# A change to a kernel

A Trainium2 kernel in raw Bass. Each change is traced through the code before it is run; then its result is given, and at the end why.

## The inputs

From the reference program:

~~~python
D_MODEL = 1024
BATCH = 1
SEQ = 256
DEPTH = 2
GRID_W = 64
CTX_LEN = 256
N_MIXERS = 2
N_HYENA = (DEPTH + N_MIXERS - 1) // N_MIXERS
N_MLSTM = DEPTH // N_MIXERS
N_SUB = 3
N_MOD = 3 * N_SUB
D_FF = 2816
NORM_EPS = 1e-6
POS_BASE = 10000.0
HY_ORDER = 2
HY_SHORT = 3
HY_EMB = 33
HY_BANDS = (HY_EMB - 1) // 2
HY_FILT_HIDDEN = 64
HY_DECAY_SLOW = -math.log(1e-2) / 1.5
HY_DECAY_FAST = -math.log(1e-2) / 0.3
ML_INNER = 2 * D_MODEL
ML_HEADS = 4
ML_HEAD_DIM = ML_INNER // ML_HEADS
ML_QKV_BLOCK = 4
ML_CONV = 3
ML_CHUNK = 64
ML_NORM_EPS = 1e-5
ML_FGATE_BIAS_LO = 3.0
ML_FGATE_BIAS_HI = 6.0
kernel_name = 'hyena_mlstm_macaron_dit'
~~~

The reference program's inputs, by name, type and shape:

~~~text
x: float32 [1, 256, 1024]
c: float32 [1, 1024]
ctx: float32 [1, 256, 1024]
c_ctx: float32 [1024]
ada_w: float32 [2, 1024, 9216]
ada_b: float32 [2, 9216]
norm_g: float32 [2, 3, 1024]
final_g: float32 [1024]
ffn_w_in: float32 [2, 2, 1024, 5632]
ffn_w_out: float32 [2, 2, 2816, 1024]
hy_w_in: float32 [1, 1024, 3072]
hy_b_in: float32 [1, 3072]
hy_conv_w: float32 [1, 3, 3072]
hy_conv_b: float32 [1, 3072]
hy_f_w1: float32 [1, 33, 64]
hy_f_b1: float32 [1, 64]
hy_f_w2: float32 [1, 64, 64]
hy_f_b2: float32 [1, 64]
hy_f_w3: float32 [1, 64, 4096]
hy_f_b3: float32 [1, 4096]
hy_f_freq: float32 [1, 2, 64]
hy_log_decay: float32 [1, 2, 2, 1024]
hy_skip: float32 [1, 2, 1024]
hy_w_out: float32 [1, 1024, 1024]
hy_b_out: float32 [1, 1024]
ml_w_up: float32 [1, 1024, 4096]
ml_conv_w: float32 [1, 3, 2048]
ml_conv_b: float32 [1, 2048]
ml_w_q: float32 [1, 512, 4, 4]
ml_w_k: float32 [1, 512, 4, 4]
ml_w_v: float32 [1, 512, 4, 4]
ml_w_gate: float32 [1, 6144, 16]
ml_b_gate: float32 [1, 16]
ml_norm_g: float32 [1, 2048]
ml_skip: float32 [1, 2048]
ml_w_down: float32 [1, 2048, 1024]
~~~

## The kernel

This version passes the check below. Parts that the changes do not touch are left out, as marked.

~~~python
import math
from contextlib import ExitStack
import numpy as np
import concourse.bass as bass
from concourse import mybir
F32 = mybir.dt.float32
F32R = mybir.dt.float32r
ALU = mybir.AluOpType
ACT = mybir.ActivationFunctionType
P = 128
D = 1024
KT = D // P
CTX = 256
LAT = 256
TOK = CTX + LAT
# ... lines 16 to 22 left out
HEADS = 4
DH = INNER // HEADS
# ... lines 25 to 34 left out
ALLC, CTXC, LATC = slice(0, TOK), slice(0, CTX), slice(CTX, TOK)
SEQS = ((slice(0, CTX), 0), (slice(CTX, TOK), 1))
# ... lines 37 to 39 left out
def column_places():
    at, n = {}, 0
    for name, k in (("norm_g", 48), ("final_g", 8), ("hy_b_in", 24), ("hy_conv_w", 72), ("hy_conv_b", 24),
# ... lines 43 to 45 left out
                    ("neg_t", 2), ("tap_mask", 2), ("one", 1), ("cond_sel", 2), ("gate_sel", 16), ("warm", 1)):
# ... lines 47 to 49 left out
def build(nc, dram):
    at, n_vec = column_places()
    with ExitStack() as ctx:
        place = [-(-nc.sbuf_base // 64) * 64]
        def fixed(name, shape, dt=F32):
            n = int(np.prod(shape[1:])) * 4
            t = nc.alloc_sbuf_tensor_at(name, shape, dt, offset=place[0])
            place[0] += -(-n // 32) * 32
            return t
        def over(name, shape, offset, dt=F32):
            return nc.alloc_sbuf_tensor_at(name, shape, dt, offset=offset)
        def sem(name):
            return ctx.enter_context(nc.semaphore(name))
        h = fixed("h", [P, KT, TOK])
        act_at = place[0]
        act_hi = fixed("act_hi", [P, KT, TOK], F32R)
        act_lo = fixed("act_lo", [P, KT, TOK], F32R)
        w_raw = fixed("w_raw", [P, 2, BLK])
        w_hi_at = place[0]
        w_hi = fixed("w_hi", [P, 2, BLK], F32R)
        w_lo_at = place[0]
        w_lo = fixed("w_lo", [P, 2, BLK], F32R)
        ada_at = place[0]
        ada_raw = fixed("ada_raw", [P, 2, 4, 512])
        scr_at = place[0]
        scratch = fixed("scratch", [P, 24, TOK])
        tmp_at = place[0]
        place[0] += 8192
        kst_at = place[0]
        place[0] += 32768
        vec = fixed("vec", [P, n_vec])
        mods = fixed("mods", [P, 144, 2])
        mod_cols = mods[:].rearrange("p a b -> p (a b)")
        coef_a = fixed("coef_a", [P, NSUB, KT, 2])
        coef_g = fixed("coef_g", [P, NSUB, KT, 2])
        ident = fixed("ident", [P, P])
        ones = fixed("ones", [P, P])
# ... lines 87 to 92 stand in the diff
        hidden = scratch
        silu_g = over("silu_g", [P, 2, TOK], tmp_at)
        ada_part = over("ada_part", [P, 512], tmp_at + 4096)
        cond_bc = over("cond_bc", [P, 2, D], ada_at)
        ada_w = over("ada_w", [P, 2, D], ada_at + 8192)
        ada_prod = over("ada_prod", [P, D], scr_at + FT * TOK * 4)
        nrm = scr_at + 32768
        tn = over("tn", [P, 4, TOK], nrm)
        sq = over("sq", [P, 2, TOK], nrm + 8192)
        diag = over("diag", [P, 4, P], nrm + 12288)
        sq_sum = over("sq_sum", [P, TOK], nrm + 14336)
        w3aug = over("w3aug", [P, 2, 2, 512], scr_at)
# ... lines 105 to 114 left out
        hsq = over("hsq", [P, 3, 2, TOK], act_at + 12288)
# ... lines 116 to 124 left out
        dft_h = over("dft_h", [P, 2, 2, P], ada_at + 8192)
        dft_i = over("dft_i", [P, 2, 2, 256], ada_at + 10240)
# ... lines 127 to 132 left out
        w4 = over("w4", [P, 3, IT, 4], kst_at + 24576)
        v_tok = over("v_tok", [P, 4, INNER], kst_at)
        score = over("score", [P, HEADS, 2, TOK], scr_at)
        xs = over("xs", [P, IT, LAT], scr_at + 16384)
        xc_head = over("xc_head", [P, HT, TOK], scr_at + 32768)
        q_head = over("q_head", [P, HT, LAT], scr_at + 40960)
        xc = over("xc", [P, 2, TOK], scr_at + 45056)
        bd = over("bd", [P, 2, HT, 3, P], ada_at)
        zs = over("zs", [P, IT, LAT], scr_at + 32768)
        row_i = over("row_i", [P, 2, TOK], tmp_at)
        row_f = over("row_f", [P, 2, TOK], tmp_at + 4096)
        row_c = over("row_c", [P, 2, TOK], ada_at)
# ... lines 145 to 152 stand in the diff
        pt = over("pt", [P, 2, 4, P], tmp_at + 4096)
        acols = cond_pad[:].rearrange("p k c -> p (k c)")
        ym = over("ym", [P, IT, LAT], scr_at)
        out_sb = over("out_sb", [P, KT, LAT], scr_at)
        ps = ctx.enter_context(nc.psum_tensor("ps", [P, 8, 512], F32))
        s_const, s_tok, s_pos = sem("const_loaded"), sem("tokens_loaded"), sem("pos_loaded")
        s_mlp, s_fdft = sem("mlp_loaded"), sem("filter_dft_loaded")
        s_w3 = [sem(f"w3_loaded{u}") for u in range(4)]
        s_decay = [sem(f"decay_loaded{u}") for u in range(4)]
        s_dft, s_bdt, s_mask, s_out = sem("dft_loaded"), sem("gate_w_loaded"), sem("mask_loaded"), sem("out_stored")
        w_loaded = [sem("w_loaded0"), sem("w_loaded1")]
        w_hi_done, w_lo_done, w_used = sem("w_hi_done"), sem("w_lo_done"), sem("w_used")
# ... lines 165 to 180 left out
        pad_zero, pad_ready, conv_step = sem("pad_zero"), sem("pad_ready"), sem("conv_step")
# ... lines 182 to 190 left out
        v_done, v_evac, gates_out = sem("v_done"), sem("v_evac"), sem("gates_out")
        sc_done, sc_evac, z_evac = sem("sc_done"), sem("sc_evac"), sem("z_evac")
        sel_done, row_act, row_dve = sem("sel_done"), sem("row_act"), sem("row_dve")
# ... lines 194 to 211 left out
        def tap_bank(u, t):
            return 6 if u == 3 else 2 * t
        def spreads(n):
            return n + max(0, min(n, 5) - 2)
        def rb_bank(n):
            return 6 if n else 4
        def head_bank(hd):
            return 6 if hd else 5
        def turn_bank(st):
            return 4 if st == 1 else 6
        def inv_bank(st):
# ... lines 223 to 230 stand in the diff
             "taps2_0", "im1", "re1", "sums1", "taps2_1",
             "im2", "re2", "sums2", "taps3_0",
             "taps3_1", "sums3", "im3", "re3"])}
        ACT_F = {s: i + 1 for i, s in enumerate(
            ["sin0", "decay0", "window0_0", "window0_1", "sin1",
             "decay1", "window1_0", "squares0", "im0", "window1_1", "re0",
             "decay2", "window2_0", "squares1", "im1", "window2_1", "re1", "hsq0", "hsq1",
             "decay3", "window3_0", "squares2", "hsq2", "im2", "hsq3", "re2", "window3_1",
             "squares3", "im3", "re3", "std"])}
        DVE_F = {s: i + 1 for i, s in enumerate(
            ["ones_row"] + [f"arg{g}_{k}" for g in range(2) for k in range(7)]
# ... lines 242 to 247 left out
        R = slice(0, HEADS)
        block = ctx.enter_context(nc.Block())
        @block.sync
        def _(sp):
# ... lines 252 to 267 left out
            def decay_rates(u):
                if u >= 2:
                    sp.wait_ge(f_act, ACT_F[f"window{u - 2}_1"])
                sp.dma_start(edecay[:, u % 2].rearrange("p d c -> p (d c)"),
                             dram["log_decay"][u].to_broadcast([P, 1024])).then_inc(s_decay[u], 16)
# ... lines 273 to 277 left out
            sp.dma_start(ones[:], dram["ones"]).then_inc(s_const, 16)
            sp.dma_start(ident[:], dram["ident"]).then_inc(s_const, 16)
# ... lines 280 to 301 left out
            sp.dma_start(mask[:], dram["mask"]).then_inc(s_mask, 16)
# ... lines 303 to 319 left out
        def _(pool):
# ... lines 321 to 326 left out
            pool.dma_start(cond_bc[:].rearrange("p c k -> p (c k)"),
                           dram["cond_rows"].to_broadcast([P, 2 * D])).then_inc(cond_loaded, 16)
# ... lines 329 to 341 left out
            for it in range(8):
                hd, jt = it // 2, it % 2
                now, rest = slice(CTX + jt * P, CTX + jt * P + P), slice(CTX + P, TOK)
                pool.wait_ge(sc_evac, hd + 1)
                if jt == 0:
                    pool.tensor_copy(h[:, it, P:CTX], score[:, hd, jt, rest])
                else:
                    pool.memset(h[:, it, 0:P], 0.0)
                pool.tensor_tensor(h[:, it, jt * P:jt * P + P], score[:, hd, jt, now], mask[:, 1],
                                   ALU.mult).then_inc(masked, 1)
                pool.wait_ge(masked, 2 * it + 1)
                if jt == 0:
                    pool.memset(score[:, hd, jt, rest], 0.0)
                pool.tensor_tensor(score[:, hd, jt, now], score[:, hd, jt, now], mask[:, 0], ALU.mult).then_inc(masked, 1)
        @block.scalar
        def _(act):
            def split_w(g, i=0):
# ... lines 359 to 363 left out
                act.activation(w_hi[:, g % 2, :], w_raw[:, g % 2, :], ACT.Copy).then_inc(w_hi_done, 1)
            def squares(n, cols):
                act.activation(col("warm"), col("one"), ACT.Sqrt)
# ... lines 367 to 379 left out
            def root(n, cols):
                w = (cols.stop - cols.start) // P
                act.wait_ge(ss_done, n + 1)
                act.activation(cols4[:, 0, 0:w], ss_col(n, 0, w), ACT.Sqrt, bias=col("eps_norm")).then_inc(std_ready, 1)
# ... lines 384 to 403 left out
            def ffn_in(f, cols, first_out):
# ... lines 405 to 417 left out
                if f > 0:
                    act.activation(col("warm"), col("one"), ACT.Silu)
                step(0)
                p0 = 1
                if f == 0:
# ... lines 423 to 427 left out
                    act.activation(rnorm[:].rearrange("p o c -> p (o c)"), ps[:, 5, 16:32], ACT.Sqrt,
                                   bias=col("eps_filt")).then_inc(f_act, 1)
# ... lines 430 to 433 left out
            def out_proj(o, cols, src, first_ready):
                g0, nb = OUT_BLOCKS[o], OUT_N[o]
                def split_in(b, i=0):
# ... lines 437 to 445 left out
                    act.activation(act_hi[:, s:s + 2, cols], src(b, i), ACT.Copy).then_inc(in_hi, 1)
# ... lines 447 to 464 left out
            act.activation(cond_pad[:, :, 0:2], col("cond", 0, 16).rearrange("p (k c) -> p k c", c=2),
# ... lines 466 to 470 left out
            def decay(u):
                act.wait_ge(s_decay[u], 16)
                e = edecay[:, u % 2]
                act.activation(e, e, ACT.Exp).then_inc(f_act, 1)
            def windows(u, t):
# ... lines 476 to 480 left out
                for dr in range(2):
                    last = act.activation(window3[:, t, dr] if u == 3 else window[:, dr, t], edecay[:, u % 2, dr],
                                          ACT.Exp, scale=col("neg_t", t))
                last.then_inc(f_act, 1)
            def ada_copy(q):
# ... lines 486 to 488 left out
                act.activation(ada_part[:], ps[:, 4, :], ACT.Copy).then_inc(ada_evac, 1)
# ... lines 490 to 497 left out
            def spectrum_odd(u, part):
                act.wait_ge(f_pe, PE_F[f"{('re', 'im')[part]}{u}"])
                act.activation(kst[:, u // 2, 2 * part + 1, u % 2 * 512:u % 2 * 512 + 512], ps[:, spectrum_banks(u, part)[1], :],
                               ACT.Copy).then_inc(f_act, 1)
# ... lines 502 to 532 left out
            act.activation(col("warm"), col("one"), ACT.Sqrt)
# ... lines 534 to 548 left out
            def hy_in(j, i=0):
                for t in range(2):
                    tile = 2 * j + t
                    if tile == 0:
                        act.wait_ge(pad_zero, 1)
# ... lines 554 to 562 left out
            def turned_in(st):
# ... lines 564 to 566 left out
                act.activation(zt[:, st % 2], ps[:, turn_bank(st):turn_bank(st) + 2, :], ACT.Copy).then_inc(t_evac, 1)
# ... lines 568 to 577 left out
            for st in range(8):
# ... lines 579 to 583 left out
                act.activation(zf[:, (st + 1) % 2].rearrange("p (a t) n -> p a t n", t=2)[:, :, 1], ps[:, 2:4, :],
                               ACT.Copy).then_inc(odd_ready, 1)
# ... lines 586 to 597 left out
            def head_matrix(hd):
                act.wait_ge(m_done, hd + 1)
                act.activation(bd[:, hd % 2, :, 0, :], ps[:, head_bank(hd), :].rearrange("p (a c) -> p a c", a=HT),
                               ACT.Copy).then_inc(m_evac, 1)
            head_matrix(0)
            act.activation(col("warm"), col("one"), ACT.Silu)
            for j in range(8):
                for t in range(2):
                    tile = 2 * j + t
                    if tile == 0:
                        act.wait_ge(pad_zero, 2)
# ... lines 609 to 612 left out
                    act.activation(pad[:, t, :, 1:257],
                                   ps[:, 2 * (j % 2) + t, :].rearrange("p (s n) -> p s n", s=2),
                                   ACT.Copy).then_inc(xm_ready, 1)
# ... lines 616 to 626 left out
                    act.activation(xc_head[:, tile % HT, :], xc[:, t, :], ACT.Silu).then_inc(xc_ready, 1)
                for t in range(2):
                    tile = 2 * j + t
                    act.wait_ge(q_done, tile + 1)
                    act.activation(q_head[:, tile % HT, :], ps[:, 4 + t, 0:LAT], ACT.Copy).then_inc(q_evac, 1)
                for t in range(2):
                    tile = 2 * j + t
                    act.wait_ge(v_done, tile + 1)
                    act.activation(v_tok[:, :, tile * P:tile * P + P],
                                   ps[:, 6, :].rearrange("p (a c) -> p a c", a=4), ACT.Copy).then_inc(v_evac, 1)
                if j == 7:
                    split_w(G_MLUP + 10)
# ... lines 639 to 645 stand in the diff
                    act.activation(score[:, j // 2], ps[:, 4:6, :], ACT.Copy, scale=DH ** -0.5).then_inc(sc_evac, 1)
            act.wait_ge(xs_done, IT)
            def z_step(z, split=True):
                act.wait_ge(w_used, G_MLUP + 9 + z)
                src = ps[:, 0:2, LATC] if z == 0 else ps[:, 2 + z % 2, :].rearrange("p (t n) -> p t n", t=2)
                act.activation(zs[:, 2 * z:2 * z + 2, :], src, ACT.Silu).then_inc(z_evac, 1)
                if split:
                    split_w(G_MLUP + 10 + z)
            z_step(0, split=False)
            act.wait_ge(row_dve, ROW["abs"])
            act.activation(row_c[R], row_c[R], ACT.Exp, scale=-1.0).then_inc(row_act, 1)
            split_w(G_MLUP + 11)
            act.wait_ge(row_act, 1)
# ... lines 659 to 667 stand in the diff
            act.wait_ge(rcol_ready, 1)
            def weights(it):
                hd, jt = it // 2, it % 2
                act.wait_ge(bc_done, hd + 1)
                if it >= 2:
                    act.wait_ge(pt_done, it - 1)
                for dr in range(2):
                    c = (dr * 2 + jt) * HEADS + hd
                    act.activation(pd[it % 2][:, dr, :], ps[:, 4 + dr, :], ACT.Exp,
                                   bias=acols[:, c:c + 1]).then_inc(a_exp, 1)
            def values(it):
                act.wait_ge(pv_done, it + 1)
                hd = it // 2
                act.activation(ht[it % 2][:, 2 * hd:2 * hd + 2], ps[:, 7 - 7 * (it % 2), :].rearrange("p (a n) -> p a n", a=2),
                               ACT.Copy).then_inc(pv_evac, 1)
            def deviation(g):
                act.wait_ge(stat_done, 8 * (g + 1))
                act.activation(acols[:, 152 + 4 * g:156 + 4 * g],
                               acols[:, 64 + 8 * g:72 + 8 * g].rearrange("p (a b) -> p a b", b=2)[:, :, 1],
                               ACT.Sqrt, bias=col("eps_ml")).then_inc(hn_std, 1)
            def normalize(g):
                act.wait_ge(hn_ready, 2 * g + 2)
                for it in range(4 * g, 4 * g + 4):
                    act.wait_ge(pv_evac, it + 1)
                    hv = ht[it % 2][:, it // 2 * 2:it // 2 * 2 + 2]
                    act.activation(hv, hv, ACT.Identity, scale=acols[:, 160 + it:161 + it],
                                   bias=acols[:, 176 + it:177 + it]).then_inc(hn_norm, 1)
            def turned(it):
# ... lines 696 to 698 left out
                act.activation(pt[:, it % 2], ps[:, 6 - 5 * (it % 2), :].rearrange("p (a c) -> p a c", a=4),
                               ACT.Copy).then_inc(pt_evac, 1)
# ... lines 701 to 732 left out
        def _(dve):
            def split_w(g, i=0):
# ... lines 735 to 737 left out
                dve.tensor_tensor(w_lo[:, g % 2, :], w_raw[:, g % 2, :], w_hi[:, g % 2, :].bitcast(F32),
                                  ALU.subtract).then_inc(w_lo_done, 1)
            def split_first(g):
# ... lines 741 to 743 left out
                c = slice(0, 1536)
                dve.tensor_tensor(w_lo[:, g % 2, c], w_raw[:, g % 2, c], w_hi[:, g % 2, c].bitcast(F32),
                                  ALU.subtract).then_inc(w_lo_part, 1)
            def split_last(g):
                c = slice(1536, 2048)
                dve.tensor_tensor(w_lo[:, g % 2, c], w_raw[:, g % 2, c], w_hi[:, g % 2, c].bitcast(F32),
                                  ALU.subtract).then_inc(w_lo_done, 1)
            def ada_bias(q):
                dve.wait_ge(ada_cols, q + 1)
                b = vec[:, bass.ds(at["ada_b"] + 4 * q, 4)].rearrange("p (a b) -> p a b", b=1)
                dve.tensor_tensor(mods[:, bass.ds(4 * q, 4), :], ps[:, 5, 0:8].rearrange("p (a b) -> p a b", b=2),
                                  b.to_broadcast([P, 4, 2]), ALU.add).then_inc(ada_mods, 1)
            def ada_tile(c, i=0, per=4):
# ... lines 757 to 760 left out
                for cd in range(2):
                    dve.scalar_tensor_tensor(ada_w[:, s] if cd else ada_prod[:], ada_w[:, s], 1.0, cond_bc[:, cd],
                                             ALU.mult, ALU.mult,
                                             accum_out=mod_cols[:, bass.ds(2 * (ADA_FIRST + c) + cd + 2 * per * i, 1)]
                                             ).then_inc(adaw_used, 1)
            def biased(t, n):
                m = mods[:, t:t + n, :]
                b = col("ada_b", t, n).rearrange("p (a b) -> p a b", b=1).to_broadcast([P, n, 2])
                return dve.tensor_tensor(m, m, b, ALU.add)
            def scales(n):
# ... lines 771 to 776 left out
                g = col("norm_g", 8 * n, 8).rearrange("p (a b) -> p a b", b=1).to_broadcast([P, KT, 2])
                dve.scalar_tensor_tensor(coef_a[:, n], mods[:, 24 * n + 8:24 * n + 16, :], 1.0, g,
                                         ALU.add, ALU.mult).then_inc(coef_a_ready, 1)
            def gates(n):
# ... lines 781 to 783 left out
                dve.tensor_scalar(coef_g[:, n], mods[:, 24 * n + 16:24 * n + 24, :], 1.0 if n % 3 == 1 else 0.5,
                                  None, ALU.mult).then_inc(coef_g_ready, 1)
# ... lines 786 to 791 left out
            def rms_diag(n, cols):
# ... lines 793 to 796 left out
                for t in range(0, w, 2 if 2 <= n <= 4 else w):
                    e = t + 2 if 2 <= n <= 4 else w
                    dve.tensor_tensor(diag[:, t:e, :],
                                      ident[:].rearrange("p (a c) -> p a c", a=1).to_broadcast([P, e - t, P]),
                                      cols4[:, 1, t:e].rearrange("p (t a) -> p t a", a=1).to_broadcast([P, e - t, P]),
                                      ALU.mult).then_inc(diag_ready, 1)
            def scaled(n, cols, final=False):
# ... lines 804 to 807 left out
                def lo(k):
# ... lines 809 to 811 left out
                    for c, cd in SEQS:
                        if c.start >= cols.start:
                            last = dve.scalar_tensor_tensor(act_lo[:, k, c], tn[:, k % 4, c],
                                                            mods[:, 24 * n + k, cd:cd + 1],
                                                            act_hi[:, k, c].bitcast(F32), ALU.add, ALU.subtract)
                    last.then_inc(u_ready, 1)
                for k in range(KT):
                    if final:
                        dve.scalar_tensor_tensor(out_sb[:, k, :], h[:, k, cols], col("final_g", k),
                                                 ps[:, rb[cols.start], cols],
                                                 ALU.mult, ALU.mult).then_inc(out_ready, 1)
# ... lines 823 to 825 left out
                    for c, cd in SEQS:
                        if c.start >= cols.start:
                            if k == 0 and c == LATC and 2 <= n <= 4:
                                dve.wait_ge(rb_ready, spreads(n) + 2)
                            last = dve.scalar_tensor_tensor(tn[:, k % 4, c], h[:, k, c], coef_a[:, n, k, cd:cd + 1],
                                                            ps[:, rb[c.start], c], ALU.mult, ALU.mult)
# ... lines 832 to 846 left out
            def ffn_in(f, cols, first_out, c0=0, n_ada=0, between=()):
                g0 = G_FFN[f]
                def step(p, i=0, ada=False):
# ... lines 850 to 857 left out
                    dve.tensor_tensor(hidden[:, bass.ds(2 * p + 2 * i, 2), cols], silu_g[:, :, cols],
                                      ps[:, 2:4, cols], ALU.mult).then_inc(mul_done, 1)
# ... lines 860 to 879 left out
            def out_proj(o, cols):
                g0, nb = OUT_BLOCKS[o], OUT_N[o]
                def split_in(b, src, i=0):
                    dve.wait_ge(in_hi, IN_BEFORE[o] + b + 1 + 2 * i)
                    s = 2 * (b % 2)
                    dve.tensor_tensor(act_lo[:, s:s + 2, cols], src(b, i), act_hi[:, s:s + 2, cols].bitcast(F32),
                                      ALU.subtract).then_inc(in_lo, 1)
# ... lines 887 to 899 left out
                def rest(c0=None):
# ... lines 901 to 916 left out
                    for m in range(KT):
                        dve.wait_ge(y_done, 8 * o + m + 1)
                        for c, cd in SEQS:
                            if c.start >= cols.start:
                                last = dve.scalar_tensor_tensor(h[:, m, c], ps[:, m, c], coef_g[:, o, m, cd:cd + 1],
                                                                h[:, m, c], ALU.mult, ALU.add)
# ... lines 923 to 944 left out
            for stage in range(2):
                n = DVE_F[f"arg{stage}_0"] - 1
                dve.wait_ge(f_pe, PE_F[f"mlp{stage}"])
                bias = col("f_b1" if stage == 0 else "f_b2")[0:FILT]
                dve.tensor_scalar(X, ps[0:FILT, 2, 0:256], bias, col("f_freq", stage)[0:FILT],
                                  ALU.add, ALU.mult).then_inc(f_dve, 1)
                dve.wait_ge(f_dve, n + 1)
                dve.tensor_scalar(N, X, 1.0 / two_pi, magic, ALU.mult, ALU.add).then_inc(f_dve, 1)
                dve.wait_ge(f_dve, n + 2)
                dve.tensor_scalar(N, N, magic, None, ALU.subtract).then_inc(f_dve, 1)
                dve.wait_ge(f_dve, n + 3)
                dve.scalar_tensor_tensor(X, N, -c1, X, ALU.mult, ALU.add).then_inc(f_dve, 1)
                dve.wait_ge(f_dve, n + 4)
                dve.scalar_tensor_tensor(X, N, -c2, X, ALU.mult, ALU.add).then_inc(f_dve, 1)
                dve.wait_ge(f_dve, n + 5)
                dve.scalar_tensor_tensor(X, N, -c3, X, ALU.mult, ALU.add).then_inc(f_dve, 1)
                dve.wait_ge(f_dve, n + 6)
                dve.tensor_scalar(X, X, pi32, -pi32, ALU.min, ALU.max).then_inc(f_dve, 1)
            def taps(u, t):
# ... lines 964 to 966 left out
                win = [window3[:, t, dr] if u == 3 else window[:, dr, t] for dr in range(2)]
                dve.tensor_tensor(k[:, 0, t], ps[:, tap_bank(u, t), :], win[0], ALU.mult)
                dve.scalar_tensor_tensor(k[:, 1, t], ps[:, tap_bank(u, t) + 1, :], col("tap_mask", t), win[1],
                                         ALU.mult, ALU.mult).then_inc(f_dve, 1)
            def sum_diff(u):
# ... lines 972 to 975 left out
                dve.tensor_tensor(fsd[:, 1], k[:, 0], k[:, 1], ALU.subtract).then_inc(f_dve, 1)
                dve.tensor_tensor(fsd[:, 0], k[:, 0], k[:, 1], ALU.add).then_inc(f_dve, 1)
            def spectrum_out(u, part):
# ... lines 979 to 982 left out
                dve.tensor_tensor(k[:, 1], even, k[:, 1], ALU.subtract).then_inc(f_dve, 1)
# ... lines 984 to 992 left out
            def add_positions(half):
# ... lines 994 to 1000 left out
                dve.tensor_tensor(x, x, y.to_broadcast([P, 4, 4, 64]), ALU.add).then_inc(h_ready, 4)
# ... lines 1002 to 1040 left out
            def fold_filter_norm():
# ... lines 1042 to 1044 left out
                dve.tensor_tensor(col("hy_skip", 0, 16), col("hy_skip", 0, 16), rn, ALU.mult).then_inc(f_dve, 1)
                dve.reciprocal(rn, rn).then_inc(f_dve, 1)
                dve.wait_ge(f_dve, DVE_F["rstd"])
                for first in (at["hy_conv_w"], at["hy_conv_w"] + 24, at["hy_conv_w"] + 48, at["hy_conv_b"]):
                    w = vec[:, first + 8:first + 24]
                    last = dve.tensor_tensor(w, w, rn, ALU.mult)
# ... lines 1051 to 1054 left out
            dve.memset(pad[:], 0.0).then_inc(pad_zero, 1)
            def conv(dst, t, w0, wn, b0, tile, i, per, step_sem):
# ... lines 1057 to 1059 left out
                dve.tensor_scalar(dst, pad[:, t, :, 1:257], c(w0 + wn), c(b0), ALU.mult, ALU.add).then_inc(step_sem, 1)
                dve.wait_ge(step_sem, n + 1)
                dve.scalar_tensor_tensor(dst, pad[:, t, :, 0:256], c(w0), dst, ALU.mult, ALU.add).then_inc(step_sem, 1)
                dve.wait_ge(step_sem, n + 2)
                dve.scalar_tensor_tensor(dst, pad[:, t, :, 2:258], c(w0 + 2 * wn), dst,
                                         ALU.mult, ALU.add).then_inc(step_sem, 1)
# ... lines 1066 to 1082 left out
            for u in range(4):
                dve.wait_ge(k_skip, u + 1)
                k = kst[:, u // 2, 0:2, u % 2 * 512:u % 2 * 512 + 512]
                dve.tensor_tensor(k, k, ps[:, SKIP_BANKS[u], :].rearrange("p (a n) -> p a n", a=1).to_broadcast([P, 2, 512]),
# ... lines 1087 to 1089 left out
            b_out = col("hy_b_out", 0, 8).rearrange("p (a b) -> p a b", b=1).to_broadcast([P, KT, 2])
            own(dve.tensor_tensor(gb[:], coef_g[:, 1], b_out, ALU.mult))
# ... lines 1092 to 1107 left out
            def butterfly(st):
# ... lines 1109 to 1112 left out
                dve.tensor_tensor(z[:, :, 1], ps[:, 0:2, :], z[:, :, 1], ALU.subtract).then_inc(fwd_evac, 1)
            def pointwise(st):
# ... lines 1115 to 1121 left out
                parts = (slice(0, 256), slice(256, 512)) if st in (0, 7) else (slice(0, 512),)
                for part in parts:
                    zr, zi, kr, ki = z[:, 0:2, part], z[:, 2:4, part], k[:, 0:2, part], k[:, 2:4, part]
                    a, b = pwa[:, :, part], pwb[:, :, part]
                    dve.tensor_tensor(a, zi, ki, ALU.mult)
                    own(dve.tensor_tensor(b, zr, ki, ALU.mult))
                    dve.wait_ge(hy_step, steps[0])
                    own(dve.tensor_tensor(zr, zr, kr, ALU.mult))
                    own(dve.tensor_tensor(zi, zi, kr, ALU.mult))
                    dve.wait_ge(hy_step, steps[0] - 1)
                    dve.tensor_tensor(zr, zr, a, ALU.subtract)
                    dve.wait_ge(hy_step, steps[0])
                    dve.tensor_tensor(zi, zi, b, ALU.add).then_inc(pw_done if part.stop == 512 else pw_half, 1)
            def gate(st):
# ... lines 1136 to 1142 left out
                dve.tensor_tensor(v, y, x, ALU.mult).then_inc(z_done, 1)
# ... lines 1144 to 1160 left out
            def gate_weights():
                dve.wait_ge(s_bdt, 64)
                for kind in range(3):
                    w = w4[:, kind].rearrange("p t (j a) -> p t j a", a=1).to_broadcast([P, IT, 4, 16])
                    ins = dve.tensor_tensor(wg4[:, kind], wg4[:, kind], w, ALU.mult)
                ins.then_inc(comb_step, 1)
                dve.wait_ge(comb_step, 1)
                for kind in range(3):
                    ins = dve.tensor_tensor(wg4[:, kind, :, 0:2], wg4[:, kind, :, 0:2], wg4[:, kind, :, 2:4], ALU.add)
                ins.then_inc(comb_step, 1)
                dve.wait_ge(comb_step, 2)
                for kind in range(3):
                    ins = dve.tensor_tensor(wg4[:, kind, :, 0], wg4[:, kind, :, 0], wg4[:, kind, :, 1], ALU.add)
                ins.then_inc(comb_step, 1)
                dve.wait_ge(comb_step, 3)
                dve.tensor_tensor(w_comb[:, :, 0], wg4[:, 0, :, 0], wg4[:, 1, :, 0], ALU.add)
                dve.tensor_copy(w_comb[:, :, 1], wg4[:, 2, :, 0]).then_inc(comb_step, 1)
            ffn(2, 3, ALLC, c0=104, n_ada=6, between=(gate_weights,))
            norm(4, ALLC)
# ... lines 1180 to 1185 stand in the diff
                    dve.wait_ge(xm_ready, tile + 1)
                    if j > 0:
                        dve.wait_ge(xc_ready, tile - 1)
                    dst = xc[:, t, :].rearrange("p (s n) -> p s n", s=2)
                    conv(dst, t, at["ml_conv_w"], 16, at["ml_conv_b"], tile, 0, 0, xc_step)
                split_w(G_MLUP + j + 2)
                for t in range(2):
                    tile = 2 * j + t
                    dve.wait_ge(xc_ready, tile + 1)
                    dve.tensor_scalar(xs[:, tile, :], xc_head[:, tile % HT, LATC], col("ml_skip", tile), None,
                                      ALU.mult).then_inc(xs_done, 1)
            split_w(G_MLUP + 10)
            dve.wait_ge(v_done, IT)
            dve.memset(cond_pad[:], 0.0).then_inc(row_dve, 1)
# ... lines 1200 to 1206 stand in the diff
                                  ALU.add).then_inc(row_dve, 1)
                dve.tensor_scalar(row_f[R, dr], ps[R, 5 + 2 * dr, :], col("b_gate", 2 * dr + 1)[R], None,
                                  ALU.add).then_inc(row_dve, 1)
            dve.wait_ge(row_dve, ROW["f1"])
            dve.scalar_tensor_tensor(row_c[R], row_f[R], -1.0, row_f[R], ALU.mult, ALU.max).then_inc(row_dve, 1)
            split_w(G_MLUP + 11)
            dve.wait_ge(row_act, 2)
            dve.scalar_tensor_tensor(row_f[R], row_f[R], 0.0, row_c[R], ALU.min, ALU.subtract).then_inc(row_dve, 1)
            def scans(out, src, second, op, steps_of):
                dve.wait_ge(row_dve, ROW[steps_of[0]] - 1)
                for dr in range(2):
                    for part, c in enumerate((slice(0, CTX), slice(CTX, TOK))):
                        def view(x):
                            return x[:, ::-1] if dr else x
                        if part == 0:
                            init = 0.0
                        else:
                            init = out[R, dr, CTX - 1:CTX] if dr == 0 else out[R, dr, 0:1]
                            dve.wait_ge(row_dve, ROW[steps_of[2 * dr]])
                        s = view(src[R, dr, c])
                        dve.tensor_tensor_scan(view(out[R, dr, c]), s, zeros if second is None else s, init,
                                               op, op).then_inc(row_dve, 1)
            scans(row_d, row_f, None, ALU.add, ("cum0", "cum1", "cum2", "cum3"))
            dve.wait_ge(row_dve, ROW["cum3"])
            dve.wait_ge(masked, 16)
            dve.tensor_tensor(row_g[R], row_i[R], row_d[R], ALU.subtract).then_inc(row_dve, 1)
            split_w(G_MLUP + 12)
# ... lines 1234 to 1239 stand in the diff
            rc = acols[:, 0:32].rearrange("p (q d j e) -> p q d j e", q=2, d=2, j=2)
            def stats(it):
                dve.wait_ge(pv_evac, it + 1)
                hv = ht[it % 2][:, it // 2 * 2:it // 2 * 2 + 2]
                dve.bn_stats(acols[:, 104 + 6 * it:110 + 6 * it], hv).then_inc(stat_done, 1)
                dve.wait_ge(stat_done, 2 * it + 1)
                dve.bn_aggr(acols[:, 64 + 2 * it:66 + 2 * it], acols[:, 104 + 6 * it:110 + 6 * it]).then_inc(stat_done, 1)
            def inverse_std(g):
                a, b = 4 * g, 4 * g + 4
                dve.wait_ge(hn_std, g + 1)
                dve.reciprocal(acols[:, 160 + a:160 + b], acols[:, 152 + a:152 + b]).then_inc(hn_ready, 1)
                dve.wait_ge(hn_ready, 2 * g + 1)
                dve.scalar_tensor_tensor(acols[:, 176 + a:176 + b],
                                         acols[:, 64 + 2 * a:64 + 2 * b].rearrange("p (a b) -> p a b", b=2)[:, :, 0],
                                         -1.0, acols[:, 160 + a:160 + b], ALU.mult, ALU.mult).then_inc(hn_ready, 1)
            def gate_heads(g, halves):
                dve.wait_ge(z_evac, 8)
                for half in halves:
                    c0 = 8 * g + 4 * half
                    for ct in range(c0, c0 + 4):
                        dve.wait_ge(hnt_done, (ct | 1) + 1)
                        dve.scalar_tensor_tensor(ym[:, ct, :], ps[:, 2 + ct // 2 % 4, ct % 2 * 256:ct % 2 * 256 + 256],
                                                 col("ml_norm_g", ct), xs[:, ct, :], ALU.mult, ALU.add).then_inc(ym_step, 1)
                    dve.wait_ge(ym_step, c0 + 4)
                    dve.tensor_tensor(ym[:, c0:c0 + 4], ym[:, c0:c0 + 4], zs[:, c0:c0 + 4], ALU.mult).then_inc(ym_ready, 1)
            for it in range(8):
                hd, jt = it // 2, it % 2
# ... lines 1267 to 1273 left out
                dve.scalar_tensor_tensor(p[:, 0, :], p[:, 0, :], 1.0, score[:, hd, jt, :], ALU.min, ALU.mult,
                                         accum_out=qn[:, 0:1]).then_inc(a_dve, 1)
                dve.wait_ge(a_exp, 2 * it + 2)
                dve.scalar_tensor_tensor(p[:, 1, 0:CTX], p[:, 1, 0:CTX], 1.0, score[:, hd, jt, 0:CTX], ALU.min, ALU.mult,
                                         accum_out=qn[:, 1:2]).then_inc(a_dve, 1)
                dve.scalar_tensor_tensor(p[:, 1, LATC], p[:, 1, LATC], 1.0, h[:, it, 0:CTX], ALU.min, ALU.mult,
# ... lines 1280 to 1283 left out
                dve.scalar_tensor_tensor(rd, qn, -1.0, qn, ALU.mult, ALU.max).then_inc(a_dve, 1)
                dve.wait_ge(a_dve, n + 5)
                dve.tensor_tensor(rd, rd, rc[:, 1, :, jt, hd], ALU.max).then_inc(a_dve, 1)
# ... lines 1287 to 1289 left out
                dve.tensor_scalar(p[:, 0, :], p[:, 0, :], rd[:, 0:1], None, ALU.mult).then_inc(a_dve, 1)
                dve.wait_ge(a_dve, n + 8)
                dve.scalar_tensor_tensor(p[:, 0, :], p[:, 1, :], rd[:, 1:2], p[:, 0, :], ALU.mult, ALU.add).then_inc(a_dve, 1)
# ... lines 1293 to 1313 left out
        def _(pe):
# ... lines 1315 to 1328 left out
            def in_block(g, i, bank, cols, frees=False):
# ... lines 1330 to 1333 left out
                for k in range(KT):
                    for t in range(2):
                        c = slice(t * P, t * P + P)
# ... lines 1337 to 1341 left out
            def in_pair(g, cols, norm_n):
                wh = [w_hi[:, (g + b) % 2, :].rearrange("p (k c) -> p k c", c=256) for b in range(2)]
                wl = [w_lo[:, (g + b) % 2, :].rearrange("p (k c) -> p k c", c=256) for b in range(2)]
                c = [slice(t * P, t * P + P) for t in range(2)]
# ... lines 1346 to 1401 left out
            def ada_turn(q):
# ... lines 1403 to 1405 left out
                for t in range(4):
                    mm = pe.matmul(ps[:, 5, 2 * t:2 * t + 2], ada_part[:, t * P:t * P + P], col("cond_sel", 0, 2),
                                   start=True, stop=True)
                mm.then_inc(ada_cols, 1)
            def square_sums(n, cols):
                w = (cols.stop - cols.start) // P
                def column(t, x, start):
                    c = slice(cols.start + t * P, cols.start + t * P + P)
                    return pe.matmul(ss_col(n, t, 1), x[:, c], col("mean_w"), start=start, stop=not start)
# ... lines 1415 to 1424 left out
            def token_square_sums(half, tokens):
                pe.wait_ge(f_dve, DVE_F[f"hadd{half}"])
                for t in tokens:
                    for i in range(2):
                        mm = pe.matmul(ss_col(0, t, 1), hsq[:, 2 * half, i, t * P:t * P + P], col("mean_w"),
# ... lines 1430 to 1433 left out
            def rms_rows(n, cols):
                w = (cols.stop - cols.start) // P
                pe.wait_ge(diag_ready, spreads(n) + 1)
                if 2 <= n <= 4:
                    pe.matmul(ps[:, rb_bank(n), CTXC], ones[:], diag[:, 0:2, :], start=True, stop=True).then_inc(rb_ready, 1)
                    pe.wait_ge(diag_ready, spreads(n) + 2)
                    pe.matmul(ps[:, 4, LATC], ones[:], diag[:, 2:4, :], start=True, stop=True).then_inc(rb_ready, 1)
                else:
                    pe.matmul(ps[:, rb_bank(n), cols], ones[:], diag[:, 0:w, :], start=True, stop=True).then_inc(rb_ready, 1)
            def skip_rows(u):
                if u == 0:
                    pe.wait_ge(f_dve, DVE_F["skip"])
                for ct in range(4):
                    mm = pe.matmul(ps[:, SKIP_BANKS[u], ct * P:ct * P + P],
                                   col("hy_skip", 4 * u + ct).to_broadcast([P, P]), ident[:], start=True, stop=True)
                mm.then_inc(k_skip, 1)
            def head_matrix(hd):
                pe.wait_ge(bd_loaded[hd % 2], 16 * (hd // 2 + 1))
                if hd > 0:
                    pe.wait_ge(v_evac, HT * hd)
                for k in range(HT):
                    b = bd[:, hd % 2, k]
                    mm = pe.matmul(ps[:, head_bank(hd), k * P:k * P + P], b[:, 0], b[:, 1], start=True, stop=True)
# ... lines 1457 to 1562 left out
            def taps(u, t):
# ... lines 1564 to 1572 left out
                for dr in range(2):
                    mm = pe.matmul(ps[:, tap_bank(u, t) + dr, :], fsin[0:FILT + 1, t * P:t * P + P],
                                   tap_weights(u)[:, dr], start=True, stop=True)
# ... lines 1576 to 1583 left out
            def sums(u):
                pe.wait_ge(f_dve, DVE_F[f"all{u}"])
                for ct in range(4):
                    c = 16 + 4 * u + ct
                    mm = pe.matmul(ps[:, 5, c:c + 1], (fsq3 if u == 3 else fsq)[:, 0, 0, ct * P:ct * P + P], col("one"),
# ... lines 1589 to 1632 left out
            def turn(st):
# ... lines 1634 to 1642 left out
                for t in range(2):
                    for ct in range(4):
                        n = slice(s * 256 + t, s * 256 + 256, 2)
                        mm = pe.transpose(ps[:, turn_bank(st) + t, ct * P:ct * P + P], hyp[:, 4 * c + ct, n], ident[:])
# ... lines 1647 to 1713 left out
            def qkv(j):
                hd = j // 2
                if j % 2 == 0:
                    pe.wait_ge(m_evac, hd + 1)
                    if hd > 0:
                        pe.wait_ge(sc_evac, hd)
                for t in range(2):
# ... lines 1721 to 1724 left out
                    pe.matmul(ps[:, 4 + t, 0:LAT], bd[:, hd % 2, tile % HT, 0], xc_head[:, tile % HT, LATC],
                              start=True, stop=True).then_inc(q_done, 1)
                values(j, 0)
                for t in range(2):
                    tile = 2 * j + t
                    for kind, x in enumerate((xc_head[:, tile % HT, :], pad[:, t, :, 1:257])):
# ... lines 1731 to 1734 left out
            in_pair(G_MLUP, ALLC, 4)
            for j in range(8):
                if j % 2 == 0 and j > 0:
                    head_matrix(j // 2)
                if j > 0:
                    up(j + 1)
                qkv(j)
                if j % 2:
                    hd = j // 2
                    pe.wait_ge(q_evac, HT * (hd + 1))
                    for jt in range(2):
                        for k in range(HT):
# ... lines 1747 to 1759 stand in the diff
                pe.wait_ge(w_lo_done, g + 1)
                if z == 1:
                    pe.wait_ge(xm_ready, 16)
                elif z > 2:
                    pe.wait_ge(z_evac, z - 1)
                wh = w_hi[:, g % 2, :].rearrange("p (k c) -> p k c", c=256)
                wl = w_lo[:, g % 2, :].rearrange("p (k c) -> p k c", c=256)
                for t in range(2):
                    c = slice(t * P, t * P + P)
# ... lines 1769 to 1799 stand in the diff
                if it >= 2:
                    pe.wait_ge(pt_evac, it - 1)
                elif it == 0:
                    pe.wait_ge(rcol_ready, 1)
                for q in range(4):
                    mm = pe.transpose(ps[:, 6 - 5 * (it % 2), q * P:q * P + P], pd[it % 2][:, 0, q * P:q * P + P], ident[:])
                mm.then_inc(pt_done, 1)
            def turn_h(g):
                pe.wait_ge(a_exp, 16)
                pe.wait_ge(z_evac, 8)
                for ct in range(8 * g, 8 * g + 8):
                    pe.wait_ge(hn_norm, 2 * (ct // HT + 1))
                    if g == 1:
                        pe.wait_ge(ym_step, 2 * (ct // 2) - 6)
                    for jt in range(2):
                        mm = pe.transpose(ps[:, 2 + ct // 2 % 4, ct % 2 * 256 + jt * P:ct % 2 * 256 + jt * P + P],
                                          ht[jt][:, ct // 2, ct % 2 * P:ct % 2 * P + P], ident[:])
                    mm.then_inc(hnt_done, 1)
            def weighted(it):
                hd = it // 2
# ... lines 1820 to 1822 left out
                for q in range(4):
                    mm = pe.matmul(ps[:, 7 - 7 * (it % 2), :], pt[:, it % 2, q, :], v_tok[:, q, hd * DH:(hd + 1) * DH],
# ... lines 1825 to 1828 left out
            spread(1)
# ... lines 1830 to 1833 left out
            for it in range(2, 8):
                turn_p(it)
                if it in (2, 4):
                    spread(it // 2 + 1)
# ... lines 1838 to 1843 left out
def constants():
# ... lines 1845 to 1859 left out
    rows = LAT // 64
    ang_r, ang_c = np.arange(rows, dtype=f)[:, None] * omega, np.arange(64, dtype=f)[:, None] * omega
# ... lines 1862 to 1866 left out
    mask = np.stack([s <= j, s >= j], axis=1).astype(f)
    return {"t_norm": t_norm, "feats": feats, "dft_f": fwd.astype(f), "dft_i": inv.astype(f),
            "pos": pos, "mask": mask}
def lay_out(x, c, ctx, c_ctx, ada_w, ada_b, norm_g, final_g, ffn_w_in, ffn_w_out, hy_w_in, hy_b_in, hy_conv_w,
# ... lines 1871 to 1918 left out
    vec[:HEADS, at["b_gate"]:at["b_gate"] + 4] = np.asarray(ml_b_gate)[0].reshape(4, HEADS).T
# ... lines 1920 to 1930 left out
    for g in range(4):
        for k in range(16):
            vec[32 * g + k, at["gate_sel"] + k] = 1.0
# ... lines 1934 to 1937 left out
    tokens = np.concatenate([np.asarray(ctx)[0], np.asarray(x)[0]]).T.reshape(KT, P, TOK).transpose(1, 0, 2)
# ... lines 1939 to 1945 left out
    bd = diag3.reshape(3, HEADS, HT, P, P).transpose(1, 3, 2, 0, 4)
# ... lines 1947 to 1949 left out
    return {
        "w_stream": w_stream, "ada_stream": ada_stream[:2 * ADA_PAIRS], "ada_rows": ada_rows,
        "cond_rows": cond_rows, "vec": vec, "ident": np.eye(P, dtype=f),
        "ones": np.ones((P, P), f), "fsmall": fsmall, "dft_f": const["dft_f"], "dft_i": const["dft_i"],
        "w3aug": by_unit(np.concatenate([np.asarray(hy_f_w3)[0], np.asarray(hy_f_b3)])).transpose(1, 0, 2, 3),
        "log_decay": by_unit(np.asarray(hy_log_decay).reshape(1, -1)).reshape(1, 4, 1024).transpose(1, 0, 2), "tokens": tokens, "pos": const["pos"],
        "wg4": wg4, "w4": w4, "bd": bd, "mask": const["mask"],
# ... lines 1957 to 1969 left out
~~~

## The check

Each version is built for the chip and then run in the instruction-level simulator with its race detector on. The run must end, and the outputs must be finite and agree with the reference within bounds. A version can fail by a data race, a semaphore race, a deadlock, NaN or inf, wrong values, a read of memory that it has not written, or a refusal by the build. The simulator fills memory that was never written with NaN and refuses most reads of bytes that still belong to an earlier tile.

## Change 1, to the kernel above

~~~diff
--- before.py
+++ after.py
@@ -87,6 +87,9 @@
         cols4 = fixed("cols4", [P, 2, 4])
         cond_pad = fixed("cond_pad", [P, KT, 32])
         rnorm = fixed("rnorm", [P, 2, KT])
+        mask = fixed("mask", [P, 2, P])
+        gate_pick = fixed("gate_pick", [P, 16], F32R)
+        head_pick = fixed("head_pick", [P, HEADS], F32R)
         assert place[0] <= nc.sbuf_usable_end, place[0] - nc.sbuf_usable_end
         def col(name, i=0, n=1):
             return vec[:, at[name] + i:at[name] + i + n]
@@ -145,8 +148,11 @@
         row_d = over("row_d", [P, 2, TOK], ada_at + 4096)
         row_e = over("row_e", [P, 2, TOK], ada_at + 8192)
         row_g = over("row_g", [P, 2, TOK], ada_at + 12288)
-        gsum = over("gsum", [P, TOK], ada_at + 12288)
-        mask = over("mask", [P, 2, P], ada_at + 14336)
+        row_ghi = over("row_ghi", [P, 2, TOK], ada_at, F32R)
+        row_glo = over("row_glo", [P, 2, TOK], ada_at + 12288, F32R)
+        gsum = over("gsum", [P, 2, TOK], ada_at + 12288)
+        gsum_hi = over("gsum_hi", [P, TOK], ada_at + 12288, F32R)
+        gsum_lo = over("gsum_lo", [P, TOK], ada_at + 14336, F32R)
         pd = [over("pd0", [P, 2, TOK], tmp_at), over("pd1", [P, 2, TOK], ada_at + 4096)]
         w_comb = over("w_comb", [P, IT, 2, 16], tmp_at + 4160)
         ht = [over(f"ht{j}", [P, KT, TOK], act_at + 16384 * j)[:, :, 0:CTX] for j in range(2)]
@@ -223,8 +229,8 @@
             return 0 if st == 7 else 4
         SKIP_BANKS = (5, 7, 4, 6)
         ROW = {s: i + 1 for i, s in enumerate(
-            ("zero", "gsum0", "gsum1", "i0", "f0", "i1", "f1", "abs", "lf", "cum0", "cum1", "cum2", "cum3", "g",
-             "max0", "max1", "max2", "max3", "m"))}
+            ("zero", "gsum0", "gsum1", "glow0", "glow1", "glow2", "glow3", "i0", "f0", "i1", "f1", "abs", "lf", "cum0", "cum1", "cum2", "cum3", "g",
+             "max0", "max1", "max2", "max3", "m", "glo"))}
         PE_F = {s: i + 1 for i, s in enumerate(
             ["mlp0", "mlp1", "taps0_0", "taps0_1",
              "taps1_0", "im0", "re0", "sums0", "taps1_1",
@@ -639,7 +645,7 @@
                     act.wait_ge(v_done, IT)
                     act.wait_ge(pad_zero, 3)
                     for g in (2, 3):
-                        act.activation(gsum[32 * g:32 * g + 16, :], ps[32 * g:32 * g + 16, 7, :],
+                        act.activation(gsum_hi[32 * g:32 * g + 16, :], ps[32 * g:32 * g + 16, 7, :],
                                        ACT.Copy).then_inc(gates_out, 1)
                 if j % 2:
                     act.wait_ge(sc_done, j // 2 + 1)
@@ -659,9 +665,11 @@
             act.activation(row_c[R], row_c[R], ACT.Ln, bias=col("one")[R]).then_inc(row_act, 1)
             z_step(1, split=False)
             z_step(2)
+            act.wait_ge(row_dve, ROW["g"])
+            act.activation(row_ghi[R], row_g[R], ACT.Copy).then_inc(row_act, 1)
             z_step(3)
             act.wait_ge(row_dve, ROW["m"])
-            act.activation(row_c[R], row_d[R], ACT.Exp, scale=-1.0).then_inc(row_act, 1)
+            act.activation(row_i[R], row_d[R], ACT.Exp, scale=-1.0).then_inc(row_act, 1)
             act.wait_ge(rcol_done, 1)
             act.activation(acols[:, 0:16], ps[:, 6, 0:16], ACT.Copy, scale=-1.0)
             act.activation(acols[:, 16:32], ps[:, 6, 16:32], ACT.Copy).then_inc(rcol_ready, 1)
@@ -1180,6 +1188,8 @@
             split_w(G_MLUP + 1)
             dve.memset(pad[:], 0.0).then_inc(pad_zero, 1)
             dve.memset(gsum[:], 0.0).then_inc(pad_zero, 1)
+            dve.tensor_copy(gate_pick[:], col("gate_sel", 0, 16)).then_inc(pad_zero, 1)
+            dve.tensor_copy(head_pick[:], ident[:, 0:HEADS]).then_inc(pad_zero, 1)
             for j in range(8):
                 for t in range(2):
                     tile = 2 * j + t
@@ -1200,7 +1210,14 @@
             zeros = cond_pad[R].rearrange("p k c -> p (k c)")
             dve.wait_ge(pad_zero, 3)
             for g in range(2):
-                dve.tensor_copy(gsum[32 * g:32 * g + 16, :], ps[32 * g:32 * g + 16, 7, :]).then_inc(row_dve, 1)
+                dve.tensor_copy(gsum_hi[32 * g:32 * g + 16, :], ps[32 * g:32 * g + 16, 7, :]).then_inc(row_dve, 1)
+            for g in range(4):
+                q = slice(32 * g, 32 * g + 16)
+                if g < 2:
+                    dve.wait_ge(row_dve, ROW[f"gsum{g}"])
+                else:
+                    dve.wait_ge(gates_out, g - 1)
+                dve.tensor_tensor(gsum_lo[q, :], ps[q, 7, :], gsum_hi[q, :], ALU.subtract).then_inc(row_dve, 1)
             dve.wait_ge(sel_done, 1)
             for dr in range(2):
                 dve.tensor_scalar(row_i[R, dr], ps[R, 4 + 2 * dr, :], col("b_gate", 2 * dr)[R], None,
@@ -1234,6 +1251,8 @@
             scans(row_e, row_g, True, ALU.max, ("max0", "max1", "max2", "max3"))
             dve.wait_ge(row_dve, ROW["max3"])
             dve.tensor_tensor(row_d[R], row_d[R], row_e[R], ALU.add).then_inc(row_dve, 1)
+            dve.wait_ge(row_act, 3)
+            dve.tensor_tensor(row_glo[R], row_g[R], row_ghi[R], ALU.subtract).then_inc(row_dve, 1)
             split_w(G_MLUP + 13)
             dve.wait_ge(rcol_ready, 1)
             dve.wait_ge(sc_evac, HEADS)
@@ -1747,13 +1766,15 @@
                             mm = pe.matmul(ps[:, 4 + jt, :], q_head[:, k, jt * P:jt * P + P], xc_head[:, k, :],
                                            start=k == 0, stop=k == HT - 1)
                     mm.then_inc(sc_done, 1)
-            pe.wait_ge(row_dve, ROW["gsum1"])
+            pe.wait_ge(pad_zero, 5)
+            pe.wait_ge(row_dve, ROW["glow3"])
             pe.wait_ge(gates_out, 2)
             pe.wait_ge(v_evac, IT)
             for r in (2, 3, 0, 1):
                 if r == 0:
                     pe.wait_ge(sc_evac, HEADS)
-                mm = pe.matmul(ps[R, 4 + r, :], col("gate_sel", 4 * r, 4), gsum[:], start=True, stop=True)
+                pe.matmul(ps[R, 4 + r, :], gate_pick[:, 4 * r:4 * r + 4], gsum_hi[:], start=True, stop=False)
+                mm = pe.matmul(ps[R, 4 + r, :], gate_pick[:, 4 * r:4 * r + 4], gsum_lo[:], start=False, stop=True)
             mm.then_inc(sel_done, 1)
             def z_block(z, middle=None):
                 g = G_MLUP + 8 + z
@@ -1769,31 +1790,32 @@
                     for k in range(KT):
                         mm = product(ps[:, 2 + z % 2, t * LAT:t * LAT + LAT], (wh[:, k, c], wl[:, k, c]),
                                      (act_hi[:, k, LATC], act_lo[:, k, LATC]), k == 0, k == KT - 1)
-                    if t == 0 and middle:
-                        middle()
+                        if middle and t == 1 and k == KT // 2:
+                            middle()
                 mm.then_inc(w_used, 1)
             def spread(hd):
                 if hd:
                     pe.wait_ge(a_exp, 4 * hd)
                 else:
-                    pe.wait_ge(row_dve, ROW["g"])
+                    pe.wait_ge(row_dve, ROW["glo"])
+                pick = head_pick[R, hd:hd + 1].to_broadcast([HEADS, P])
                 for dr in range(2):
-                    mm = pe.matmul(ps[:, 4 + dr, :], ident[R, hd:hd + 1].to_broadcast([HEADS, P]),
-                                   row_g[R, dr, :], start=True, stop=True)
+                    pe.matmul(ps[:, 4 + dr, :], pick, row_ghi[R, dr, :], start=True, stop=False)
+                    mm = pe.matmul(ps[:, 4 + dr, :], pick, row_glo[R, dr, :], start=False, stop=True)
                 mm.then_inc(bc_done, 1)
             z_block(1)
             z_block(2)
             z_block(3)
-            spread(0)
             def row_columns():
-                pe.wait_ge(row_act, 3)
-                for q, rows in enumerate((row_e, row_c)):
+                pe.wait_ge(row_act, 4)
+                for q, rows in enumerate((row_e, row_i)):
                     for dr in range(2):
                         for jt in range(2):
                             o0 = ((q * 2 + dr) * 2 + jt) * HEADS
                             mm = pe.transpose(ps[:, 6, o0:o0 + HEADS], rows[R, dr, CTX + jt * P:CTX + jt * P + P],
                                               ident[R, 0:HEADS])
                 mm.then_inc(rcol_done, 1)
+                spread(0)
             z_block(4, row_columns)
             def turn_p(it):
                 pe.wait_ge(a_dve, A_STEPS * (it + 1))
~~~

### Trace

1. The hunks in order.
- `mask` becomes fixed; new F32R `gate_pick` [P,16] and `head_pick` [P,4].
- New F32R overlays: `row_ghi` at `ada_at`, `row_glo` at +12288, `gsum_hi` at +12288, `gsum_lo` at +14336; F32 `gsum` doubles to 4096 bytes.
- `ROW` gains `glow0..3` (4..7) and `glo`; now `g`=18, `m`=23, `glo`=24.
- ACT: gate copies go to `gsum_hi`.
- ACT: new copy `row_g` to `row_ghi` on `row_act`; the last Exp writes `row_i` in place of `row_c`.
- DVE: two copies fill the picks, `pad_zero` +2.
- DVE: copies to `gsum_hi`; four subtracts into `gsum_lo`.
- DVE: subtract into `row_glo`.
- PE: new waits; selection matmuls into banks 4..7 become hi/lo pairs.
- PE: `middle()` moves; `spread` uses hi/lo pairs; `spread(0)` moves into `row_columns`.

2. Space. Fixed growth is 1024 + 64 + 32 = 1120 bytes per partition. The total cannot be formed, since `BLK`, `n_vec` and `NSUB` are left out. `row_glo` and `gsum` end at 12288 + 4096 = 16384, the size of `ada_raw` (2·4·512·4). `bd` is 2·4·3·128·4 = 12288 bytes and stops where `gsum` starts.

3. `pad_zero`. DVE increments: first `pad` memset 1, second 2, `gsum` memset 3, `gate_pick` 4, `head_pick` 5. Can a pick copy meet the waits for 2 or 3? The Trainium skill, page "PSUM — Partial Sum Buffer", states that the VectorE queue is strict FIFO and that an increment attached to an engine instruction fires on its completion. All five come from that one queue, so 3 remains the `gsum` memset. `pe.wait_ge(pad_zero, 5)` covers both picks. `vec` and `ident` are read long after their loads.

4. `row_dve` through the gate sums. `zero`=1, `gsum0`=2, `gsum1`=3, then four subtracts 4..7, matching `ROW`. Trip g=0 waits for 2, g=1 for 3, which closes the same-engine read of `gsum_hi[0:16]` and `gsum_hi[32:48]`. Trip g=2 waits `gates_out` ≥ 1 (ACT copy of partitions 64..79), g=3 waits ≥ 2 (96..111). Whether `gates_out` has other increments is left out; `pe.wait_ge(gates_out, 2)` agrees with two.

5. Bank 7. DVE reads quadrants 0 and 1 while ACT reads 2 and 3. DVE enters quadrant 2 only after ACT's quadrant 2 copy completes, and quadrant 3 likewise. The PE overwrite of `ps[R, 7, :]` (r=3) stands behind `glow3` and `gates_out` 2. The matmuls that filled bank 7 are left out; `dve.wait_ge(v_done, IT)` precedes all reads.

6. Selection matmuls. They read all 128 partitions of `gsum_hi[:]` and `gsum_lo[:]`. Under those names only partitions 32g..32g+15 are written. Partitions 16..31 and their like are written by `dve.memset(gsum[:], 0.0)`, which now spans both halves, so no NaN fill remains. That write is under the F32 name `gsum`, not an F32R name. Each pair is start then accumulate in its own bank, with no other `start=True` in that bank between them.

7. `row_act`. Exp 1, Ln 2, new copy 3, final Exp 4. `dve.wait_ge(row_act, 2)` still means Ln; the new `dve.wait_ge(row_act, 3)` and `pe.wait_ge(row_act, 4)` match.

8. `row_ghi` over `row_c` and `bd`. The last read of `row_c` is DVE `lf` (13); ACT waits for 18 before the copy. `row_c` is no longer rewritten, as the Exp goes to `row_i`. The last read of `row_i` is `g` (18); ACT waits for 23. `pd0` lies over `row_i`: `weights(0)` writes it after `rcol_ready` 1, which follows `rcol_done`, the PE transposes that read `row_i`.

9. `row_glo` in place over `row_g`. `row_g` overwrote the `gsum` bytes after `dve.wait_ge(sel_done, 1)`. Readers of `row_g`: the ACT copy, closed by `row_act` 3, and the max scans, closed by `dve.wait_ge(row_dve, ROW["max3"])`. The write of `row_g` (18) was waited for by `scans`, `ROW["max0"] - 1` = 18. Values: hi + lo rebuilds g.

10. Cycle search. ACT waits `g` after `z_step(2)`. DVE `g` needs `row_act` 2 and `masked` 16, both earlier, and stands ahead of `split_w(G_MLUP + 12)`. `z_block(4)` needs `w_lo_done` ≥ G_MLUP+13, from DVE `split_w(G_MLUP + 12)`, fed by ACT's split in `z_step(2)`. Inside it PE waits `row_act` 4: ACT needs `w_used` of z=3 (done) and `m`. Then PE waits `glo`, which needs only `row_act` 3 and precedes `split_w(G_MLUP + 13)`. No wait points forward at `w_used` of z=4.

11. `middle()` at t=1, k=4. The open group is in bank 2 + 4 % 2 = 2; the inserted work writes bank 6 and banks 4, 5, so its `start=True` clears no bit of bank 2. Earlier readers of banks 4, 5, 6 are `i0`, `f0`, `i1` and `sc_evac`, all behind `row_act` 4 through `m`. ACT then reads bank 6 while `spread(0)` writes banks 4 and 5. `weights(0)` waits `bc_done` 1.

12. `mask`. It is written by `sp.dma_start(mask[:], ...)` into bytes that nothing else overlays now. The `s_mask` wait is left out.

13. Operand legality. The printed code sets two habits for F32R. Every F32R matmul operand (`w_hi`, `w_lo`, `act_hi`, `act_lo`) is written under its F32R name. Every vector read of one carries a cast: `w_hi[:, g % 2, :].bitcast(F32)`, `act_hi[:, k, c].bitcast(F32)`. The change departs three times:
- `dve.tensor_tensor(gsum_lo[q, :], ps[q, 7, :], gsum_hi[q, :], ALU.subtract)` and the `row_glo` subtract read F32R with no cast.
- Most partitions of `gsum_hi` and `gsum_lo` come from an F32 memset (step 6).
- F32R matmuls appear with 4 output partitions, and with 4 input partitions and a step-0 stationary `pick`.

The Trainium skill does not say that VectorE refuses an F32R input; its page "DMA: Bandwidth & Descriptors" notes only that a DMA reads a float32r source as float32. The PSUM page mentions float32r matmuls forcing the full column group; these outputs start at partition 0, which fits that. The subtracts have one PSUM input at most, and all operands start at the same partition.

14. Weighing. Steps 3 to 12 find every new access ordered by a printed wait, those that rest on the loads of `vec`, `ident` and `mask` aside, the three counters consistent, no cycle and no unwritten bytes. The riskiest new access for ordering is the in-place `row_glo` write over `row_g`, closed by `dve.wait_ge(row_act, 3)`. The open risk is a build refusal over the F32R operands of step 13, with the SBUF assert of step 2 behind it; no printed line or stated rule makes either certain. The forecast is a pass, held with modest confidence.

Verdict before the run: it passes the check (chance of passing: 57 in 100).

### Result

The version read memory that it had not written, or went out of bounds.

~~~text
RuntimeError: Attempt to read data for sbuf tensor gsum_hi_125 (id: 82) accessed memory that's potentially conflicting with
  - gsum_124 (line 60, 
~~~

## Trying a fix

The message refuses a read of `gsum_hi_125` (id 82) because bytes may still belong to `gsum_124`; "line 60" stands with `gsum_124`, and the text is cut there. `dve.memset(gsum[:], 0.0)` writes all 128 partitions as `gsum`. The gate copies then write only 16 partitions of each quadrant as `gsum_hi`, so 64 partitions stay with `gsum`. The selection matmul, which the change moved to `gsum_hi[:]`, reads all 128 and is likely the refused read. `gsum_lo[:]` has the same slip. Step 6 saw the name but counted only NaN. The repair zeroes both tiles under their own F32R names, ahead of count 3 of `pad_zero`. Shrinking the matmul instead would split its contraction. A zero product of `col("one")` writes F32R without reading `pad`, which ACT may already be filling.

~~~diff
--- before.py
+++ after.py
@@ -1188,5 +1188,6 @@
             split_w(G_MLUP + 1)
             dve.memset(pad[:], 0.0).then_inc(pad_zero, 1)
-            dve.memset(gsum[:], 0.0).then_inc(pad_zero, 1)
+            dve.tensor_scalar(gsum_hi[:], col("one").to_broadcast([P, TOK]), 0.0, None, ALU.mult)
+            dve.tensor_scalar(gsum_lo[:], col("one").to_broadcast([P, TOK]), 0.0, None, ALU.mult).then_inc(pad_zero, 1)
             dve.tensor_copy(gate_pick[:], col("gate_sel", 0, 16)).then_inc(pad_zero, 1)
             dve.tensor_copy(head_pick[:], ident[:, 0:HEADS]).then_inc(pad_zero, 1)
~~~

Every byte of both matmul operands is now written under the name that reads it. The second write carries the old third increment of `pad_zero`, and in-order completion on the Vector engine puts the first behind it, so waits for 3 and 5 hold. No space is added. New risk is the broadcast column as a Vector input. Behind it stand later accesses not yet run, such as the in-place `row_glo` subtract and the small F32R matmuls. A pass is likelier than not. Chance of passing: 77 in 100.

The patched version passed the check.

The run confirms the cause: with the zeros written as `gsum_hi` and `gsum_lo`, the check passes, though the patched version was not run on a chip. The same bytes held the same zeros before, so the patch settles which tensor owns them and leaves the program's values alone. No order is added and no part of the change is given up. The overlay `gsum` has no printed use left, so its line could go unless a left-out line uses it.

## Why change 1 failed

The deciding rule comes from the check's description: most reads of bytes that still belong to an earlier tensor are refused, and so was this one, even though the bytes hold finite values. The subtracts read only rewritten partitions, so among the printed reads of `gsum_hi` only the selection matmul meets such bytes; the message as printed names no instruction. Before the change, memset, copies and matmul all used the one tensor `gsum`. By the code only the checker objects: the bytes hold zeros, and `pe.wait_ge(pad_zero, 5)` orders the zeroing before the matmul.

The trace in hindsight. Step 6 held the cause and let it go: "so no NaN fill remains. That write is under the F32 name `gsum`, not an F32R name." It tested only the NaN rule and assumed that initialised bytes may be read under any name. Step 13 filed the same fact as a dtype risk for the build, and step 14's "no unwritten bytes" is false under the names read. The build accepted the version. The uncast F32R reads and small F32R matmuls of step 13 stand in the patched version too, which passes.

Step 13's "Most partitions" is a miscount: the memset alone covers 64 of the 128. Step 11's list of earlier readers is incomplete: ACT's `v_tok`, `q_head` and `bd` copies also read banks 4 to 6. Bank 6's last `v_tok` copy is ordered by `pe.wait_ge(v_evac, IT)`, and PE's earlier waits on `q_evac` and `m_evac` cover the others, so its conclusion holds. Step 5 says that `dve.wait_ge(v_done, IT)` precedes all reads of bank 7, but it holds only DVE's; ACT's two copies stand behind `act.wait_ge(v_done, IT)`, so the reads are still ordered. The printed semaphore counts recount correctly.

To carry over. When a change adds a new tensor name over the bytes of an existing one, list the bytes, by partition and column, written under the new name and compare them with each read of it. To the simulator, bytes last written under the old name, zeroed padding included, still belong to that name, and most reads of them under the new one are refused.
